# A change to a kernel

A Trainium2 kernel in raw Bass. Each change is traced through the code before it is run; then its result is given, and at the end why.

## The inputs

From the reference program:

~~~python
D_MODEL = 1024
BATCH = 1
SEQ = 256
DEPTH = 2
CHUNK = 64
N_A = DEPTH // 2
N_B = DEPTH - N_A
N_DENSE = (DEPTH + 1) // 2
N_MOE = DEPTH // 2
CONV_WIDTH = 31
HEAD_DIM = 64
N_HEADS = D_MODEL // HEAD_DIM
N_KV_HEADS = 4
GROUP = N_HEADS // N_KV_HEADS
WINDOW_CHUNKS = 2
NUM_BUCKETS = 32
MAX_DISTANCE = 128
D_FF = 2816
N_EXPERTS = 8
TOP_K = 2
D_FF_EXPERT = 3584
EPS = 1e-6
kernel_name = "yoco_conformer_swa_sink_moe"
_drawn_inputs = setup_inputs
def setup_inputs(seed: int = 0) -> dict:
    key = jax.random.key(seed)
    ks = jax.random.split(key, 32)
    f32 = jnp.float32
    def nrm(k, shape, fan_in):
        return jax.random.normal(k, shape, f32) * (fan_in ** -0.5)
    def gain(k, shape):
        return jnp.ones(shape, f32) + 0.01 * jax.random.normal(k, shape, f32)
    def small(k, shape, scale=0.01):
        return scale * jax.random.normal(k, shape, f32)
    D = D_MODEL
    return {
        "x": jax.random.normal(ks[0], (BATCH, SEQ, D), f32),
        "norm_mix_g": gain(ks[1], (DEPTH, D)),
        "norm_ffn_g": gain(ks[2], (DEPTH, D)),
        "conv_pw1_w": nrm(ks[3], (N_A, D, 2 * D), D),
        "conv_pw1_b": small(ks[4], (N_A, 2 * D)),
        "conv_dw_w": nrm(ks[5], (N_A, CONV_WIDTH, D), CONV_WIDTH),
        "conv_dw_b": small(ks[6], (N_A, D)),
        "conv_ln_g": gain(ks[7], (N_A, D)),
        "conv_ln_b": small(ks[8], (N_A, D)),
        "conv_pw2_w": nrm(ks[9], (N_A, D, D), D),
        "conv_pw2_b": small(ks[10], (N_A, D)),
        "kv_norm_g": gain(ks[11], (D,)),
        "w_k": nrm(ks[12], (D, N_KV_HEADS * HEAD_DIM), D),
        "w_v": nrm(ks[13], (D, N_KV_HEADS * HEAD_DIM), D),
        "w_q": nrm(ks[14], (N_B, D, N_HEADS * HEAD_DIM), D),
        "attn_sinks": small(ks[15], (N_B, N_HEADS), 0.5),
        "w_o": nrm(ks[16], (N_B, N_HEADS * HEAD_DIM, D), N_HEADS * HEAD_DIM),
        "rel_bias": small(ks[17], (NUM_BUCKETS, N_HEADS), 0.5),
        "ffd_w_gate": nrm(ks[18], (N_DENSE, D, D_FF), D),
        "ffd_w_up": nrm(ks[19], (N_DENSE, D, D_FF), D),
        "ffd_w_down": nrm(ks[20], (N_DENSE, D_FF, D), D_FF),
        "moe_router_w": nrm(ks[21], (N_MOE, D, N_EXPERTS), D),
        "moe_router_b": small(ks[22], (N_MOE, N_EXPERTS)),
        "moe_w_gate": nrm(ks[23], (N_MOE, N_EXPERTS, D, D_FF_EXPERT), D),
        "moe_w_up": nrm(ks[24], (N_MOE, N_EXPERTS, D, D_FF_EXPERT), D),
        "moe_w_down": nrm(ks[25], (N_MOE, N_EXPERTS, D_FF_EXPERT, D), D_FF_EXPERT),
        "final_norm_g": gain(ks[26], (D,)),
    }
def setup_inputs(seed=0):
    import zlib
    import numpy as np
    out = dict(_drawn_inputs(seed))
    spreads = {}
    factors = {'kv_norm_g': 8.0,
     'attn_sinks': 64.0,
     'final_norm_g': 31.468,
     'conv_ln_b': 2.895,
     'moe_router_b': 8.0}
    for name, (base, spread) in spreads.items():
        noise = np.random.default_rng([zlib.crc32(name.encode()), seed]).standard_normal(out[name].shape)
        drawn = base * np.exp(spread * noise) if base else spread * noise
        out[name] = __import__('jax').numpy.asarray(drawn.astype(out[name].dtype))
    for name, factor in factors.items():
        out[name] = (out[name] * factor).astype(out[name].dtype)
    return out
~~~

## The kernel

This version passes the check below. Parts that the changes do not touch are left out, as marked.

~~~python
import math
from contextlib import ExitStack
import numpy as np
import concourse.bass as bass
from concourse import mybir
P = 128
S = 256
D = 1024
TT = S // P
DC = D // P
HALF = 512
CONV = 31
CHUNK = 64
HEADS, KV_HEADS, HD = 16, 4, 64
GROUP = HEADS // KV_HEADS
BAND = 2 * CHUNK
# ... lines 17 to 30 left out
U_FFD = U_PW2 + PW2_UNITS
U_KV = U_FFD + FFD_UNITS
# ... lines 33 to 42 left out
CV_MIX0, CV_MIX1, CV_FFN0, CV_FFN1, CV_KV, CV_PW1B, CV_DWB, CV_LNG, CV_LNB, CV_ROWS = (0, 8, 16, 24, 32, 40, 56, 64, 72,
# ... lines 44 to 51 left out
def spread(ap, dim, n):
    shape = list(ap.shape)
    shape[dim] = n
    return ap.broadcast_to(shape)
# ... lines 56 to 76 left out
def trunk(nc, x, norm_mix_g, norm_ffn_g, conv_pw1_w, conv_pw1_b, conv_dw_w, conv_dw_b, conv_ln_g,
# ... lines 78 to 81 left out
    with ctx:
        def sb(name, shape, dt=F32):
            return ctx.enter_context(nc.sbuf_tensor(name, shape, dt))
        def sem(name):
            return ctx.enter_context(nc.semaphore(name))
# ... lines 87 to 101 left out
        prob = sb("prob", [P, 2, TT, GROUP, BAND])
        bias = sb("bias", [P, 2, TT, GROUP, BAND])
# ... lines 104 to 106 left out
        X = sb("X", [P, TT, D])
        R1 = sb("R1", [P, 2048])
        R2 = sb("R2", [P, DC * (S + CONV - 1)])
        R3 = sb("R3", [P, 3136])
        ident = sb("ident", [P, P])
        ones = sb("ones", [P, P])
# ... lines 113 to 117 left out
        rstd = sb("rstd", [P, 5, TT])
# ... lines 119 to 131 left out
        PB = [ctx.enter_context(nc.psum_tensor(f"bank{b}", [P, HALF], F32)) for b in range(8)]
# ... lines 133 to 135 left out
        hT = R1[:, :].rearrange("p (k s) -> p k s", k=DC)
        hTb = both[:, CHUNK:CHUNK + 2 * DC * S].rearrange("p (k a s) -> p k a s", k=DC, a=2)
        hTh, hTl = hTb[:, :, 0, :], hTb[:, :, 1, :]
# ... lines 139 to 146 left out
        vB = R1[:, 0:PE_CHUNKS * S].rearrange("p (k s) -> p k s", k=PE_CHUNKS)
        taps = prob[:, :, :, :, :].rearrange("p b t h k -> p (b t h) k")
        ln_std = R1[:, 1024:1280]
        ln_rstd = R1[:, 1280:1536]
        diag = R3[:, 2560:2816].rearrange("p (t c) -> p t c", t=TT)
# ... lines 152 to 157 left out
            return (qh[:, 0:2, :], ql[:, 0:2, :]) if i == FB - 1 else (facth, factl)
        fsil = R3[:, 0:1024].rearrange("p (b c) -> p b c", b=2)
        fact = R3[:, 1024:2048].rearrange("p (b j s) -> p b j s", b=2, j=2)
        frest = R2[:, 0:2048].rearrange("p (b a c s) -> p b a c s", b=2, a=2, c=2)
# ... lines 162 to 167 stand in the diff
        xgh = both[:, 2 * CHUNK + 2 * D:2 * CHUNK + 3 * D].rearrange("p (k s) -> p k s", k=DC)
        xgl = both[:, 2 * CHUNK + 3 * D:2 * CHUNK + 4 * D].rearrange("p (k s) -> p k s", k=DC)
        hn = prob[:, :, :, :, :].rearrange("p b t h k -> p b (t h k)")
        hnh = both[:, CHUNK:CHUNK + TT * D].rearrange("p (t d) -> p t d", t=TT)
# ... lines 172 to 208 left out
        consts = sem("consts")
        cv_T = sem("cv_T")
        cv_ready = sem("cv_ready")
        squares = sem("squares")
# ... lines 213 to 218 stand in the diff
        sig_ready = sem("sig_ready")
        glu_ready = sem("glu_ready")
        tap_act = sem("tap_act")
# ... lines 222 to 232 left out
        x_upd = sem("x_upd")
        dve = sem("dve_chain")
        fsil_ready = sem("fsil_ready")
        frest_ready = sem("frest_ready")
        fsum_ready = sem("fsum_ready")
        fact_ready = sem("fact_ready")
        k_evicted = sem("k_evicted")
        v_evicted = sem("v_evicted")
        kv_pads = sem("kv_pads")
        router_in = sem("router_in")
        scores_done = sem("scores_done")
        biased = sem("biased")
        nmax_ready = sem("nmax_ready")
# ... lines 246 to 320 left out
        def product_done(eng, n, later=0):
            if n < U_FFD:
                eng.wait_ge(units_used, n + 1)
            else:
                eng.wait_ge(halves_used, later * PASS_HALVES + half_no(n, 1) + 1)
# ... lines 326 to 339 left out
        def xT_bank(k):
            return PB[4 + k // 2][:, (k % 2) * S:(k % 2 + 1) * S]
        def own_bank(g):
            return 4 + 2 * (g % 2)
# ... lines 344 to 349 left out
        def _(sp):
# ... lines 351 to 357 left out
            for t in range(TT):
                sp.dma_start(X[:, t, :], x[0, t * P:(t + 1) * P, :]).then_inc(x_in[t], 16)
# ... lines 360 to 414 left out
            sp.dma_start(gF, spread(final_norm_g.rearrange("(a d) -> a d", a=1), 0, P)).then_inc(gf_in, 16)
            for t in range(TT):
                for half in range(2):
                    cols = slice(half * HALF, (half + 1) * HALF)
                    sp.wait_ge(final_ready, 2 * t + half + 1)
                    sp.dma_start(out[0, t * P:(t + 1) * P, cols], X[:, t, cols]).then_inc(stored, 16)
            sp.wait_ge(stored, 16 * 2 * TT)
        @block.gpsimd
        def _(pool):
            pool.memset(ident[:, :], 0.0).then_inc(consts, 1)
            pool.memset(ones[:, :], 1.0 / D).then_inc(consts, 1)
            pool.memset(mhalf[:, :], -0.5).then_inc(consts, 1)
            pool.memset(eps[:, :], EPS).then_inc(consts, 1)
            pool.memset(upad[:, :, 0:CONV - 1], 0.0).then_inc(consts, 1)
            pool.wait_ge(consts, 5)
            pool.affine_select(out=ident[:, :], in_=ident[:, :], compare_op=ALU.not_equal, fill=1.0, base=0,
                               pattern=[[-1, P]], channel_multiplier=1).then_inc(consts, 1)
            def root(n, t):
                pool.wait_ge(ms_ready, TT * n + t + 1)
                pool.tensor_tensor(rstd[:, n, t:t + 1], ms[:, n, t:t + 1], mhalf[:, t:t + 1],
# ... lines 435 to 438 left out
            pool.dma_start(pw2_bias, spread(conv_pw2_b, 0, P)).then_inc(pw2b_in, 16)
            pool.dma_start(sinks[:, :], spread(attn_sinks, 0, P)).then_inc(late_in, 16)
            pool.dma_start(rb[:, :], spread(moe_router_b, 0, P)).then_inc(late_in, 16)
            pool.dma_start(rw[:, :, :], moe_router_w[0].rearrange("(k p) e -> p k e", p=P)).then_inc(router_in, 16)
            pool.dma_start(gB[:, :], spread(norm_ffn_g[1:2, :], 0, P)).then_inc(router_in, 16)
            pool.wait_ge(bias_row, 1)
            pool.dma_start(scratch, spread(small[0:HEADS, 0:DELTAS].rearrange("h (a d) -> h a d", a=1), 1, CHUNK))\
# ... lines 446 to 449 left out
            pool.memset(ones[:, :], 1.0).then_inc(consts, 1)
            for t in range(TT):
                root(2, t)
            pool.wait_ge(xT_done, 3 * 4)
            pool.iota(iota_i, pattern=[[1, S]], base=0, channel_multiplier=0).then_inc(consts, 1)
            pool.iota(slot_i[:, :], pattern=[[-P, 2]], base=0, channel_multiplier=1).then_inc(slot_count, 1)
            pool.memset(tri, 1.0).then_inc(consts, 1)
            pool.wait_ge(consts, 9)
            pool.affine_select(out=tri, in_=tri, compare_op=ALU.is_gt, fill=0.0, base=0,
                               pattern=[[1, P]], channel_multiplier=-1).then_inc(consts, 1)
            pool.memset(KT[:, 0:CHUNK], 0.0).then_inc(kv_pads, 1)
            pool.memset(VB[0:64, 0, :], 0.0).then_inc(kv_pads, 1)
            pool.wait_ge(bias_out, 16)
            def load_bias(g):
                src = bass.AP(tensor=scratch.tensor, offset=GROUP * g * CHUNK * DELTAS + CHUNK - 1,
                              ap=[[DELTAS - 1, CHUNK], [CHUNK * DELTAS, GROUP], [1, BAND]])
                for r in range(2):
                    for t in range(TT):
                        pool.dma_start(bias[64 * r:64 * r + 64, g % 2, t, :, :], src).then_inc(bias_in[g], 16)
            def cut_bias(g):
                pool.wait_ge(bias_in[g], 64)
                pool.memset(bias[0:64, g % 2, 0, :, 0:CHUNK], -1e30).then_inc(bias_cut, 1)
# ... lines 472 to 475 left out
            for g in range(KV_HEADS):
                pool.wait_ge(rden_ready, g + 1)
                for t in range(TT):
                    pool.tensor_tensor(prob[:, g % 2, t], prob[:, g % 2, t],
# ... lines 480 to 486 stand in the diff
                pool.wait_ge(x_upd, B_X + 2 * (t + 1))
                pool.tensor_tensor(hn[:, t, :], X[:, t, :], gB[:, :], ALU.mult).then_inc(hn_ready, 1)
                root(3, t)
            pool.wait_ge(gains_ready, 1)
            for t in range(TT):
                pool.tensor_scalar(first[:, t, :], first[:, t, :], g1[:, t:t + 1], None, ALU.mult)
                ins = pool.tensor_scalar(second[:, t, :], second[:, t, :], g2[:, t:t + 1], None, ALU.mult)
            ins.then_inc(gate_step, 1)
            pool.wait_ge(gate_step, 1)
            pool.tensor_tensor(comb, first, second, ALU.add).then_inc(gate_step, 1)
# ... lines 497 to 500 left out
            for t in range(TT):
                pool.tensor_scalar(hn[:, t, :], hn[:, t, :], rstd[:, 3, t:t + 1], None, ALU.mult).then_inc(hn_scaled, 1)
# ... lines 503 to 505 left out
            for t, part in enumerate((0, 1, 0)):
                pool.dma_start(sum_rows[t * P:(t + 1) * P, :], X[:, part, :]).then_inc(sums_begun, 16)
# ... lines 508 to 511 left out
            with pool.Fori(0, final) as i:
                pool.wait_ge(idx_ready, i + 1)
                pool.tensor_tensor(row_seen[:, 0:1], spare_row[:, :], spare_row[:, :], ALU.add)
                pool.tensor_copy(row_now[:, :], row_next[:, :]).then_inc(idx_moved, 1)
                pool.wait_ge(idx_ready, i + 2)
                pool.tensor_tensor(row_seen[:, 1:2], spare_row[:, :], spare_row[:, :], ALU.add)
# ... lines 518 to 521 left out
                pool.tensor_tensor(row_seen[:, 2:3], spare_row[:, :], spare_row[:, :], ALU.add)
                pool.indirect_dma_start(out=sum_rows[:, :],
                                        out_offset=bass.IndirectOffsetOnAxis(ap=row_now[:, 0:1], axis=0),
                                        in_=y_rows[:, :], in_offset=None, compute_op=ALU.add).then_inc(y_added, 16)
                pool.wait_ge(y_added, 16 * i + 16)
            for t in range(TT):
                pool.dma_start(X[:, t, :], sum_rows[t * P:(t + 1) * P, :]).then_inc(x_back[t], 16)
# ... lines 529 to 531 left out
        def _(sa):
            vectors = [(CV_MIX0, norm_mix_g.rearrange("l (k p) -> (l k) p", p=P)),
                       (CV_FFN0, norm_ffn_g.rearrange("l (k p) -> (l k) p", p=P)),
                       (CV_KV, kv_norm_g.rearrange("(k p) -> k p", p=P)),
# ... lines 536 to 541 left out
            def norm_square(n, t, junk):
                if n == 0:
                    sa.wait_ge(x_in[t], 16)
                else:
                    sa.wait_ge(x_upd, 4 * (n - 1) + 2 * (t + 1))
                sa.activation(junk[:, t * D:(t + 1) * D], X[:, t, :], ACT.Square,
# ... lines 548 to 551 left out
            def norm_out(n, dst, gain):
                for k in (0, 1, 4, 5):
                    sa.wait_ge(xT_done, 4 * n + k // 2 + 1)
                    sa.mul(dst[:, k, :], xT_bank(k), cv[:, gain + k:gain + k + 1]).then_inc(hT_act, 1)
# ... lines 556 to 559 left out
            def make_taps(some):
                for m, (c, w) in some:
                    if m >= DIAGS:
                        sa.wait_ge(tap_used, m - DIAGS + 1)
                    sa.mul(taps[:, m % DIAGS, :], ident[:, :], dw[:, c, w:w + 1]).then_inc(tap_act, 1)
            for c in range(DC):
# ... lines 566 to 573 left out
                sa.activation(sig[:, c % 2, :], PB[2 + c // 2 % 2][:, (c % 2) * S:(c % 2 + 1) * S], ACT.Sigmoid,
                              bias=cv[:, CV_PW1B + DC + c:CV_PW1B + DC + c + 1]).then_inc(sig_ready, 1)
            def taps_to(c):
                return SHARED_TAPS + CONV * (c - DVE_CHUNKS)
            def conv_out(c):
                sa.wait_ge(tap_used, taps_to(c))
                sa.activation(v_chunk(c), PB[4 + c - DVE_CHUNKS][:, 0:S], ACT.Identity,
                              bias=cv[:, CV_DWB + c:CV_DWB + c + 1]).then_inc(v_act, 1)
# ... lines 582 to 594 left out
            for t in range(TT):
                sa.wait_ge(var_done, t + 1)
                sa.activation(ln_std[:, t * P:(t + 1) * P], PB[3 - t][:, 0:P], ACT.Sqrt,
                              bias=eps[:, 0:1]).then_inc(std_ready, 1)
            sa.activation(warm[:, 1:2], eps[:, 0:1], ACT.Silu).then_inc(tables, 1)
            for t in range(TT):
                for c in range(DC):
                    sa.wait_ge(vn_ready, 2 * t + (1 if c < DVE_CHUNKS else 2))
                    sa.activation(tokens(sq[:, c, :], t), tokens(v_chunk(c), t), ACT.Silu,
                                  bias=cv[:, CV_LNB + c:CV_LNB + c + 1],
                                  scale=cv[:, CV_LNG + c:CV_LNG + c + 1]).then_inc(s_ready, 1)
            def high_parts(n, later=0):
                for h in range(2):
# ... lines 608 to 611 left out
                    sa.copy(wh[:, place(n, h), :], ring_half(n, h)).then_inc(wh_ready, 1)
            def norm_high(n, dst, gain):
                for k in range(DC):
                    sa.wait_ge(xT_done, 4 * n + k // 2 + 1)
                    sa.mul(dst[:, k, :], xT_bank(k), cv[:, gain + k:gain + k + 1]).then_inc(h_high, 1)
            def fact_high(i):
                if 0 < i < FB - 1:
                    product_done(sa, dense_at["d", i - 1])
                sa.wait_ge(fact_ready, i + 1)
                sa.copy(fact_parts(i)[0], fact[:, i % 2]).then_inc(facth_ready, 1)
            high_parts(dense_at["g", 0])
            high_parts(dense_at["u", 0])
            norm_squares(1, R1)
            norm_high(1, hTh, CV_FFN0)
            for i in range(FB):
                product_done(sa, dense_at["g", i])
                if i >= 2:
                    sa.wait_ge(fact_ready, i - 1)
                for c in range(2):
                    sa.copy(frest[:, i % 2, 0, c, :], PB[4 + c][:, S:]).then_inc(frest_ready, 1)
# ... lines 632 to 634 left out
                product_done(sa, dense_at["u", i])
                for c in range(2):
                    sa.copy(frest[:, i % 2, 1, c, :], PB[6 + c][:, S:]).then_inc(frest_ready, 1)
                if 0 < i < FB - 1:
                    high_parts(dense_at["g", i + 1])
                fact_high(i)
                if i + 1 < FB:
# ... lines 642 to 661 stand in the diff
                sa.mul(QT[:, 2 * g:2 * g + 2, :], q_bank(g)[:, :], HD ** -0.5).then_inc(q_ready, 1)
            def exps(g):
                sa.wait_ge(nmax_ready, 2 * g + 1)
                for t in range(TT):
                    for r in range(GROUP):
                        sa.activation(prob[:, g % 2, t, r, :], prob[:, g % 2, t, r, :], ACT.Exp,
                                      bias=softm[:, g, 1, t, r:r + 1], accum_out=softm[:, g, 3, t, r:r + 1])
                sa.wait_ge(nmax_ready, 2 * g + 2)
                sa.activation(softm[:, g, 4], softm[:, g, 2], ACT.Exp).then_inc(exp_done, 1)
            def probs_T(g):
                for t in range(TT):
                    sa.wait_ge(pT_done, TT * g + t + 1)
                    sa.copy(probT[:, g % 2, t], PB[own_bank(g) + t][:, :]).then_inc(pT_act, 1)
# ... lines 675 to 693 left out
            def router_in_T(t):
                sa.wait_ge(hrT_done, t + 1)
                sa.copy(tokens(hrT[:, 0:4, :], t), PB[4 + 2 * t][:, :].rearrange("p (k s) -> p k s", k=4))\
                    .then_inc(hrT_act, 1)
            def token_high(t):
                sa.wait_ge(hn_ready, t + 1)
                sa.wait_ge(rstd_ready, 3 * TT + t + 1)
                sa.mul(hnh[:, t, :], hn[:, t, :], rstd[:, 3, t:t + 1]).then_inc(hnh_ready, 1)
            norm_square(3, 0, R1)
            router_in_T(0)
            norm_square(3, 1, R1)
# ... lines 705 to 710 left out
            def take_rows():
                for half in range(2):
                    sa.wait_ge(rows_done, half + 1)
                    sa.copy(xg_rows[:, half * HALF:(half + 1) * HALF], PB[5 + half][:, :]).then_inc(rows_ready, 1)
            def take_xg(i):
                for q in range(2):
                    sa.wait_ge(gathered, 2 * i + q + 1)
                    sa.copy(xgh[:, 4 * q:4 * q + 4, :], PB[5 + q][:, :].rearrange("p (k s) -> p k s", k=4))\
# ... lines 719 to 722 left out
            def silu(i, b):
                product_done(sa, expert_at["g", b, 1], i)
                sa.activation(act, PB[0][:, :], ACT.Silu).then_inc(sil_ready, 1)
            def act_high(i, b):
                sa.wait_ge(actT_done, i * EB + (b + 1))
                sa.copy(ath[:, :, :], PB[2][:, :].rearrange("p (j s) -> p j s", j=4)).then_inc(ath_ready, 1)
            def expert_pass(i, last):
# ... lines 730 to 736 left out
                sa.copy(gate_now[:, :], slot_sums[:, 2:3]).then_inc(gate_moved, 1)
                if last:
                    sa.wait_ge(place_done, 1)
                    sa.copy(placeT[:, :], PB[7][:, 0:S]).then_inc(place_ready, 1)
# ... lines 741 to 753 left out
                product_done(sa, expert_at["d", EB - 1, 1], i)
                for half in range(2):
                    cols = slice(half * HALF, (half + 1) * HALF)
                    if last:
                        sa.mul(yh[:, cols], PB[3 + half][:, :], gate_now[:, 0:1]).then_inc(y_high, 1)
                    else:
                        sa.mul(y_rows[:, cols], PB[3 + half][:, :], gate_now[:, 0:1]).then_inc(y_ready, 1)
# ... lines 761 to 772 left out
            for t in range(TT):
                sa.wait_ge(x_final, t + 1)
                sa.activation(R1[:, t * D:(t + 1) * D], X[:, t, :], ACT.Square,
                              accum_out=ss[:, 4, t:t + 1]).then_inc(squares, 1)
        @block.tensor
        def _(pe):
# ... lines 779 to 782 left out
            def keep_busy(bank, n):
                for _ in range(n):
                    pe.matmul(PB[bank][:, 0:P], ident[:, :], ident[:, :], start=True, stop=True)
            pe.wait_ge(consts, 6)
# ... lines 787 to 792 stand in the diff
                    for k in range(DC):
                        mm = pe.matmul(xT_bank(k)[:, t * P:(t + 1) * P], X[:, t, k * P:(k + 1) * P], diag[:, t, :],
                                       start=True, stop=True)
                        if t == TT - 1 and k % 2:
                            mm.then_inc(xT_done, 1)
            def h_ready(n, k):
                pe.wait_ge(hT_dve if k // 2 % 2 else hT_act, 4 * n + k // 4 * 2 + k % 2 + 1)
            norm_T(0)
            pe.wait_ge(taps_in, 32)
            for c in range(DC):
                mm = pe.transpose(PB[3][:, 32 * c:32 * c + CONV], rows[32:32 + CONV, c * P:(c + 1) * P],
                                  ident[32:32 + CONV, 32:32 + CONV])
# ... lines 805 to 824 left out
            def add_to_mean(chunks):
                for c in chunks:
# ... lines 827 to 830 left out
                    mm = pe.matmul(PB[7][:, 0:S], ones[:, :], v_chunk(c), start=(c == 0), stop=(c == DC - 1))
# ... lines 832 to 845 left out
            for t in range(TT):
                for c in range(DC):
                    pe.wait_ge(sq_ready, 2 * t + (1 if c < DVE_CHUNKS else 2))
                    mm = pe.matmul(PB[3 - t][:, 0:P], ones[:, :], tokens(sq[:, c, :], t), start=(c == 0),
# ... lines 850 to 873 left out
            def column_product(n, banks, act_parts, ready):
                for h in range(2):
                    split_done(pe, n, h)
                    for q in range(4):
                        k = 4 * h + q
                        ready(k)
                        for c in range(2):
                            mm = three_passes(banks(c), parts(n, h, slice(q * S + c * P, q * S + (c + 1) * P)),
# ... lines 882 to 884 left out
            def row_product(n, banks, act_parts, first, last):
# ... lines 886 to 888 left out
                for h, t in order:
                    if t == 0:
                        split_done(pe, n, h)
                    for half in range(2):
                        mm = three_passes(banks(t, half)[:, :],
                                          [a[:, h, t * P:(t + 1) * P] for a in act_parts],
                                          parts(n, h, slice(half * HALF, (half + 1) * HALF)),
# ... lines 896 to 900 left out
            def wide_product(n, banks, ready):
                for h in range(2):
                    split_done(pe, n, h)
                    for q in range(4):
                        k = 4 * h + q
                        ready(k)
                        for c in range(2):
                            wide, narrow = parts(n, h, slice(q * S + c * P, q * S + (c + 1) * P))
                            pe.matmul(banks[c][:, :], wide, hTb[:, k, :, :].rearrange("p a s -> p (a s)"),
                                      start=(k == 0), stop=False)
                            mm = pe.matmul(banks[c][:, 0:S], narrow, hTh[:, k, :], start=False, stop=(k == DC - 1))
                    mm.then_inc(halves_used, 1)
            norm_T(1)
# ... lines 914 to 923 left out
            def dense_out(i):
                pe.wait_ge(factl_ready, i + 1)
                if i == 0:
                    pe.wait_ge(x_upd, A_X)
                row_product(dense_at["d", i], x_bank, fact_parts(i), i == 0, i == FB - 1)
            dense_in(0)
            for i in range(1, FB):
# ... lines 931 to 941 stand in the diff
                        split_done(pe, U_KV + 1, k // 4)
                    mm = three_passes(PB[1][:, t * S:(t + 1) * S], (tokens(hTh[:, k, :], t), tokens(hTl[:, k, :], t)),
                                      parts(U_KV + 1, k // 4, slice(k % 4 * S, (k % 4 + 1) * S)),
                                      k == 0, k == DC - 1)
            mm.then_inc(halves_used, 2)
            def query_product(g):
                if g >= 2:
                    pe.wait_ge(q_ready, g - 1)
                elif g == 1:
                    pe.wait_ge(k_evicted, 4)
                def ready(k):
                    if g == 0:
                        pe.wait_ge(q_low, k + 1)
                column_product(U_Q + g, lambda c: q_bank(g)[:, c * S:(c + 1) * S], (qh, ql), ready)
            def scores(g):
                if g == 0:
                    pe.wait_ge(q_low, DC)
                    pe.wait_ge(k_evicted, 4)
                    pe.wait_ge(kv_pads, 2)
                pe.wait_ge(q_ready, g + 1)
                if g >= 2:
                    pe.wait_ge(o_ready, g - 1)
                for t in range(TT):
                    for c in range(2):
                        for r in range(GROUP):
                            q0, a = t * P + c * CHUNK, 64 * (r % 2)
                            at = (2 * t + r // 2) * BAND
                            mm = pe.matmul(PB[own_bank(g) + r % 2][64 * c:64 * c + 64, at:at + BAND],
# ... lines 970 to 972 left out
            def values(g):
                for t in range(TT):
                    pe.wait_ge(prob_ready, TT * g + t + 1)
# ... lines 976 to 982 stand in the diff
                    pairs = probT[:, g % 2, t].rearrange("p (j r) q -> p r j q", r=2)
                    for r in range(2):
                        for c in range(2):
                            mm = pe.matmul(o[64 * r:64 * r + 64, :, c * CHUNK:(c + 1) * CHUNK],
                                           VB[:, 2 * t + c, g * HD:(g + 1) * HD],
                                           pairs[:, r, :, c * CHUNK:(c + 1) * CHUNK], start=True, stop=True)
                mm.then_inc(pv_done, 1)
# ... lines 990 to 996 stand in the diff
            query_product(0)
            query_product(1)
            scores(0)
# ... lines 1000 to 1012 left out
            for t in range(TT):
                pe.wait_ge(x_upd, B_X + 2 * (t + 1))
                for k in range(DC):
                    mm = pe.transpose(PB[4 + 2 * t + k // 4][:, k % 4 * P:(k % 4 + 1) * P], X[:, t, k * P:(k + 1) * P],
                                      ident[:, :])
# ... lines 1018 to 1030 left out
            pe.wait_ge(consts, 10)
            pe.matmul(PB[2][:, 0:E], tri, mask[:, 0, :], start=True, stop=True)
            pe.matmul(PB[2][:, E:2 * E], tri, mask[:, 1, :], start=True, stop=False)
            pe.matmul(PB[2][:, E:2 * E], ones[:, :], mask[:, 0, :], start=False, stop=True).then_inc(rank_done, 1)
            pe.matmul(PB[3][:, 0:E], ones[:, :], mask[:, 0, :], start=True, stop=False)
            pe.matmul(PB[3][:, 0:E], ones[:, :], mask[:, 1, :], start=False, stop=True).then_inc(counts_done, 1)
# ... lines 1037 to 1155 left out
        def _(ve):
# ... lines 1157 to 1167 left out
            def scale_diag(n, t):
                root_done(n, t)
                ve.tensor_scalar(diag[:, t, :], ident[:, :], rstd[:, n, t:t + 1], None, ALU.mult)\
                    .then_inc(diag_ready, 1)
            def norm_out(n, dst, gain):
                for k in (2, 3, 6, 7):
                    ve.wait_ge(xT_done, 4 * n + k // 2 + 1)
                    ve.tensor_scalar(dst[:, k, :], xT_bank(k), cv[:, gain + k:gain + k + 1], None, ALU.mult)\
                        .then_inc(hT_dve, 1)
            def add_mix(n, t):
# ... lines 1178 to 1181 left out
                for half in range(2):
                    xs = X[:, t, half * HALF:(half + 1) * HALF]
                    ve.tensor_tensor(xs, x_bank(t, half)[:, :], xs, ALU.add).then_inc(x_upd, 1)
# ... lines 1185 to 1188 left out
            ve.wait_ge(consts, 6)
# ... lines 1190 to 1199 left out
            ve.wait_ge(xT_done, 4)
            for t in range(TT):
                ve.tensor_tensor(X[:, t, :], X[:, t, :], pw2_bias, ALU.add).then_inc(x_biased, 1)
            ve.wait_ge(cv_ready, 2)
            def glu(c):
                ve.wait_ge(sig_ready, c + 1)
                ve.scalar_tensor_tensor(out=upad[:, c, CONV - 1:], in0=PB[c // 2 % 2][:, (c % 2) * S:(c % 2 + 1) * S],
                                        scalar=cv[:, CV_PW1B + c:CV_PW1B + c + 1], in1=sig[:, c % 2, :],
                                        op0=ALU.add, op1=ALU.mult).then_inc(glu_ready, 1)
# ... lines 1209 to 1245 left out
            for t in range(TT):
# ... lines 1247 to 1250 left out
                ve.tensor_tensor(tokens(vA, t), tokens(vA, t), spread(r, 1, DVE_CHUNKS), ALU.mult)\
                    .then_inc(vn_ready, 1)
                ve.tensor_tensor(tokens(vB, t), tokens(vB, t), spread(r, 1, PE_CHUNKS), ALU.mult)\
# ... lines 1254 to 1260 left out
            def norm_low(high_part, low_part, gain):
                for k in range(DC):
                    if k % 2 == 0:
                        norm_parts[0] += 2
                        ve.wait_ge(h_high, norm_parts[0])
                    ve.scalar_tensor_tensor(out=low_part[:, k, :], in0=xT_bank(k), scalar=cv[:, gain + k:gain + k + 1],
                                            in1=high_part[:, k, :].bitcast(F32), op0=ALU.mult,
                                            op1=ALU.subtract).then_inc(h_low, 1)
            ve.wait_ge(router_in, 32)
            ve.tensor_tensor(rw[:, :, :], rw[:, :, :],
                             spread(cv[:, CV_FFN1:CV_FFN1 + DC].rearrange("p (k a) -> p k a", a=1), 2, E),
                             ALU.mult).then_inc(rwg_ready, 1)
            ve.wait_ge(late_in, 32)
            ve.tensor_scalar(nsinks[:, :], sinks[:, :], -1.0, None, ALU.mult).then_inc(nsinks_ready, 1)
# ... lines 1275 to 1281 left out
            norm_low(hTh, hTl, CV_FFN0)
            for i in range(FB):
                product_done(ve, dense_at["g", i])
                for c in range(2):
                    ve.wait_ge(frest_ready, 4 * i + c + 1)
                    ins = ve.tensor_tensor(fsil[:, i % 2, c * S:(c + 1) * S], PB[4 + c][:, 0:S], frest[:, i % 2, 0, c, :],
                                           ALU.add)
                ins.then_inc(fsum_ready, 1)
                low_parts(dense_at["d", i - 1] if i else dense_at["g", 1])
                product_done(ve, dense_at["u", i])
                for c in range(2):
                    ve.wait_ge(frest_ready, 4 * i + 2 + c + 1)
                    link(ve.tensor_tensor(fact[:, i % 2, c, :], PB[6 + c][:, 0:S], frest[:, i % 2, 1, c, :], ALU.add))
                ve.wait_ge(fsil_ready, i + 1)
                ve.tensor_tensor(fact[:, i % 2].rearrange("p j s -> p (j s)"),
                                 fact[:, i % 2].rearrange("p j s -> p (j s)"), fsil[:, i % 2, :],
                                 ALU.mult).then_inc(fact_ready, 1)
# ... lines 1299 to 1302 left out
                    .then_inc(factl_ready, 1)
                if i + 1 < FB:
                    low_parts(dense_at["u", i + 1])
            low_parts(dense_at["d", FB - 1])
# ... lines 1307 to 1315 stand in the diff
                    ve.wait_ge(q_high, k + 2)
                ve.scalar_tensor_tensor(out=ql[:, k, :], in0=xT_bank(k), scalar=cv[:, CV_MIX1 + k:CV_MIX1 + k + 1],
                                        in1=qh[:, k, :].bitcast(F32), op0=ALU.mult, op1=ALU.subtract)\
# ... lines 1319 to 1331 stand in the diff
            ve.wait_ge(nsinks_ready, 1)
            ve.wait_ge(consts, 8)
            ve.wait_ge(slot_count, 1)
            link(ve.tensor_copy(slot_no[:, :], slot_i[:, :]))
            link(ve.tensor_scalar(spare_row[:, :], slot_no[:, 0:1], float(S), None, ALU.add))
            link(ve.memset(token_cols[:, :, 1:2], 1.0))
            for t in range(TT):
                link(ve.tensor_scalar(token_cols[:, t, 0:1], slot_no[:, 0:1], float(t * P - S), None, ALU.add))
            link(ve.tensor_scalar(slot_no[:, 1:2], slot_no[:, 0:1], -1.0, None, ALU.mult))
# ... lines 1341 to 1344 left out
            def softmax_front(g):
                ve.wait_ge(bias_in[g], 64)
                ve.wait_ge(bias_cut, g + 1)
                ve.wait_ge(scores_done, g + 1)
# ... lines 1349 to 1358 stand in the diff
                ve.scalar_tensor_tensor(out=softm[:, g, 1], in0=softm[:, g, 0], scalar=-1.0, in1=nsk, op0=ALU.mult,
                                        op1=ALU.min).then_inc(nmax_ready, 1)
                ve.wait_ge(nmax_ready, 2 * g + 1)
                ve.tensor_tensor(softm[:, g, 2], softm[:, g, 1], sk, ALU.add).then_inc(nmax_ready, 1)
            def softmax_sum(g):
                ve.wait_ge(exp_done, g + 1)
                link(ve.tensor_tensor(softm[:, g, 3], softm[:, g, 3], softm[:, g, 4], ALU.add))
                ve.reciprocal(softm[:, g, 5], softm[:, g, 3]).then_inc(rden_ready, 1)
            def heads_out(g):
                ve.wait_ge(pv_done, g + 1)
                o = PB[own_bank(g)][:, :].rearrange("p (t j q) -> p t j q", t=TT, j=2)
                hi = hTh[:, 2 * g:2 * g + 2, :].rearrange("p j (t q) -> p t j q", t=TT)
                lo = hTl[:, 2 * g:2 * g + 2, :].rearrange("p j (t q) -> p t j q", t=TT)
# ... lines 1372 to 1399 left out
            def token_low(t):
                ve.wait_ge(hnh_ready, t + 1)
                ve.scalar_tensor_tensor(out=hnl[:, t, :], in0=hn[:, t, :], scalar=rstd[:, 3, t:t + 1],
                                        in1=hnh[:, t, :].bitcast(F32), op0=ALU.mult,
                                        op1=ALU.subtract).then_inc(hnl_ready, 1)
            def choose(t):
                root_done(3, t)
                ve.wait_ge(logits_done, t + 1)
                link(ve.scalar_tensor_tensor(out=logit[:, t, :], in0=PB[t][:, 0:E], scalar=rstd[:, 3, t:t + 1],
                                             in1=rb[:, :], op0=ALU.mult, op1=ALU.add))
# ... lines 1410 to 1420 left out
            ve.tensor_tensor(mask, first, second, ALU.add).then_inc(mask_ready, 1)
# ... lines 1422 to 1435 left out
            ve.tensor_tensor(g2, gexp, g1, ALU.mult).then_inc(gains_ready, 1)
# ... lines 1437 to 1445 left out
            def take_rows(i):
# ... lines 1447 to 1449 left out
                ve.scalar_tensor_tensor(out=slot_sums[:, 3:4], in0=slot_sums[:, 1:2], scalar=slot_no[:, 1:2],
                                        in1=slot_sums[:, 0:1], op0=ALU.mult, op1=ALU.add).then_inc(row_step, 1)
                ve.wait_ge(row_step, 2 * i + 2)
                ve.tensor_tensor(row_next[:, :], slot_sums[:, 3:4], spare_row[:, :], ALU.add).then_inc(idx_ready, 1)
# ... lines 1454 to 1481 left out
            def gate_up(i, b):
                ve.wait_ge(sil_ready, i * EB + (b + 1))
                product_done(ve, expert_at["u", b, 1], i)
                ve.tensor_tensor(act, PB[1][:, :], act, ALU.mult).then_inc(act_ready, 1)
            def add_share(t, banks):
                ve.wait_ge(x_back[t], 16)
                for half in range(2):
                    ve.wait_ge(o_done, 2 * t + half + 1)
                    xs = X[:, t, half * HALF:(half + 1) * HALF]
                    ve.tensor_tensor(xs, PB[banks[half]][:, :], xs, ALU.add).then_inc(o_added, 1)
# ... lines 1492 to 1536 left out
            def final_scale(t, half):
                cols = slice(half * HALF, (half + 1) * HALF)
                root_done(4, t)
                ve.scalar_tensor_tensor(out=X[:, t, cols], in0=X[:, t, cols], scalar=rstd[:, 4, t:t + 1],
                                        in1=gF[:, cols], op0=ALU.mult, op1=ALU.mult).then_inc(final_ready, 1)
# ... lines 1542 to 1552 left out
    half, exact = BUCKETS // 2, BUCKETS // 4
# ... lines 1554 to 1575 left out
~~~

## The check

Each version is built for the chip and then run in the instruction-level simulator with its race detector on. The run must end, and the outputs must be finite and agree with the reference within bounds. A version can fail by a data race, a semaphore race, a deadlock, NaN or inf, wrong values, a read of memory that it has not written, or a refusal by the build. The simulator fills memory that was never written with NaN and refuses most reads of bytes that still belong to an earlier tile.

## Change 1, to the kernel above

~~~diff
--- before.py
+++ after.py
@@ -162,6 +162,7 @@
         QT = R2[:, 0:2048].rearrange("p (k s) -> p k s", k=DC)
         KT = R3[:, 0:CHUNK + KV_HEADS * S]
         KTg = KT[:, CHUNK:].rearrange("p (j a s) -> p j a s", j=2, a=2)
+        row2 = R1[:, 0:S].rearrange("p (a s) -> p a s", a=1)
         VB = R3[:, 1088:2112].rearrange("p (c d) -> p c d", c=4)
         probT = R1[:, :].rearrange("p (b t h q) -> p b t h q", b=2, t=TT, h=GROUP)
         softm = small[:, 0:192].rearrange("p (g v t h) -> p g v t h", g=KV_HEADS, v=6, t=TT)
@@ -213,6 +214,8 @@
         ms_ready = sem("ms_ready")
         rstd_ready = sem("rstd_ready")
         diag_ready = sem("diag_ready")
+        row_made = sem("row_made")
+        row_scale = sem("row_scale")
         xT_done = sem("xT_done")
         hT_act = sem("hT_act")
         hT_dve = sem("hT_dve")
@@ -480,7 +483,7 @@
                                        spread(softm[:, g, 5, t, :].rearrange("p (h a) -> p h a", a=1), 2, BAND),
                                        ALU.mult).then_inc(prob_ready, 1)
                 if g < 2:
-                    pool.wait_ge(biased, 2 * g + 2)
+                    pool.wait_ge(biased, 4 * g + 4)
                     load_bias(g + 2)
                     cut_bias(g + 2)
             for t in range(TT):
@@ -642,20 +645,22 @@
                     high_parts(dense_at["u", i + 1])
             high_parts(dense_at["d", FB - 1])
             high_parts(U_KV)
+            norm_high(2, hTh, CV_KV)
             norm_squares(2, R1)
-            norm_high(2, hTh, CV_KV)
             high_parts(U_KV + 1)
             for k in range(DC):
                 if k % 2 == 0:
                     sa.wait_ge(h_low, DC + k + 2)
                 sa.mul(qh[:, k, :], xT_bank(k), cv[:, CV_MIX1 + k:CV_MIX1 + k + 1]).then_inc(q_high, 1)
             high_parts(U_Q)
-            product_done(sa, U_KV)
+            sa.wait_ge(row_made, 1)
+            sa.copy(row2[:, 0, :], PB[2][:, 0:S]).then_inc(row_scale, 1)
             for a in range(2):
-                sa.copy(KTg[64 * a:64 * a + 64, :, 1, :],
-                        PB[0][64:128, :].rearrange("p (j s) -> p j s", j=2)).then_inc(k_evicted, 1)
+                sa.wait_ge(k_evicted, a + 1)
+                sa.copy(KTg[64 - 64 * a:128 - 64 * a, :, a, :], KTg[64 * a:64 * a + 64, :, a, :]).then_inc(k_evicted, 1)
             sa.wait_ge(v_evicted, 3)
-            sa.copy(VB[:, 1:4:2, :], PB[1][:, :].rearrange("p (c d) -> p c d", c=2)).then_inc(v_evicted, 1)
+            for t in range(TT):
+                sa.mul(VB[:, 2 * t + 1, :], PB[1][:, t * S:(t + 1) * S], rstd[:, 2, t:t + 1]).then_inc(v_evicted, 1)
             high_parts(U_Q + 1)
             def queries(g):
                 product_done(sa, U_Q + g)
@@ -787,6 +792,19 @@
             keep_busy(1, 17)
             pe.wait_ge(params_in, 16 * 7)
             pe.transpose(PB[0][:, 0:CV_ROWS], cvrows, ident[0:CV_ROWS, 0:CV_ROWS]).then_inc(cv_T, 1)
+            def raw_T(n, t, done):
+                for half in range(2):
+                    pe.wait_ge(x_upd, 4 * (n - 1) + 2 * t + half + 1)
+                    for k in range(4 * half, 4 * half + 4):
+                        mm = pe.transpose(xT_bank(k)[:, t * P:(t + 1) * P], X[:, t, k * P:(k + 1) * P], ident[:, :])
+                        if done is not None and k % 2:
+                            mm.then_inc(done, 1)
+            def scale_row(n):
+                pe.wait_ge(diag_ready, TT * n + TT)
+                pe.wait_ge(consts, 7)
+                for t in range(TT):
+                    mm = pe.matmul(PB[0 if n == 1 else 2][:, t * P:(t + 1) * P], ones[:, :], diag[:, t, :], start=True, stop=True)
+                mm.then_inc(row_made, 1)
             def norm_T(n):
                 for t in range(TT):
                     pe.wait_ge(diag_ready, TT * n + t + 1)
@@ -931,11 +949,13 @@
                 dense_in(i)
                 dense_out(i - 1)
             dense_out(FB - 1)
-            norm_T(2)
+            raw_T(2, 0, None)
+            raw_T(2, 1, xT_done)
             pe.wait_ge(x_upd, B_X)
             def kv_input(k):
                 pe.wait_ge(h_low, DC + k + 1)
             column_product(U_KV, lambda j: PB[0][:, j * S:(j + 1) * S], (hTh, hTl), kv_input)
+            scale_row(2)
             for t in range(TT):
                 for k in range(DC):
                     if t == 0 and k % 4 == 0:
@@ -976,7 +996,7 @@
                     for r in range(GROUP):
                         mm = pe.transpose(PB[own_bank(g) + t][:, r * P:(r + 1) * P], prob[:, g % 2, t, r, :], ident[:, :])
                     mm.then_inc(pT_done, 1)
-                pe.wait_ge(v_evicted, 4)
+                pe.wait_ge(v_evicted, 5)
                 for t in range(TT):
                     pe.wait_ge(pT_act, TT * g + t + 1)
                     o = PB[own_bank(g)][:, t * S:(t + 1) * S].rearrange("p (j q) -> p j q", j=2)
@@ -990,7 +1010,7 @@
             def out_product(j):
                 if j == 0:
                     pe.wait_ge(q_ready, KV_HEADS)
-                    pe.wait_ge(v_evicted, 4)
+                    pe.wait_ge(v_evicted, 5)
                 pe.wait_ge(o_ready, j + 1)
                 row_product(U_O + j, x_bank, (hTh[:, 2 * j:2 * j + 2, :], hTl[:, 2 * j:2 * j + 2, :]), j == 0,
                             j == O_UNITS - 1)
@@ -1307,9 +1327,10 @@
             low_parts(U_KV)
             for t in range(TT):
                 add_mix(2, t)
+            norm_low(hTh, hTl, CV_KV)
+            for t in range(TT):
                 mean_square(2, t)
                 scale_diag(2, t)
-            norm_low(hTh, hTl, CV_KV)
             low_parts(U_KV + 1)
             for k in range(DC):
                 if k % 2 == 0:
@@ -1319,13 +1340,15 @@
                     .then_inc(q_low, 1)
             low_parts(U_Q)
             product_done(ve, U_KV)
+            ve.wait_ge(row_scale, 1)
             for a in range(2):
-                ve.tensor_copy(KTg[64 * a:64 * a + 64, :, 0, :],
-                               PB[0][0:64, :].rearrange("p (j s) -> p j s", j=2)).then_inc(k_evicted, 1)
+                at = slice(64 * a, 64 * a + 64)
+                ve.tensor_tensor(KTg[at, :, a, :], PB[0][at, :].rearrange("p (j s) -> p j s", j=2),
+                                 spread(row2[at], 1, 2), ALU.mult).then_inc(k_evicted, 1)
             product_done(ve, U_KV + 1)
-            ve.tensor_copy(VB[64:128, 0, :], PB[1][0:64, 0:S]).then_inc(v_evicted, 1)
-            ve.tensor_copy(VB[0:64, 2, :], PB[1][64:128, 0:S]).then_inc(v_evicted, 1)
-            ve.tensor_copy(VB[64:128, 2, :], PB[1][0:64, S:2 * S]).then_inc(v_evicted, 1)
+            for out_at, b, in_at, t in ((64, 0, 0, 0), (0, 2, 64, 0), (64, 2, 0, 1)):
+                ve.tensor_scalar(VB[out_at:out_at + 64, b, :], PB[1][in_at:in_at + 64, t * S:(t + 1) * S],
+                                 rstd[in_at:in_at + 64, 2, t:t + 1], None, ALU.mult).then_inc(v_evicted, 1)
             low_parts(U_Q + 1)
             low_parts(U_Q + 2)
             ve.wait_ge(bias_out, 16)
@@ -1349,10 +1372,12 @@
                 if g >= 2:
                     ve.wait_ge(pT_done, TT * (g - 1))
                 for r in range(2):
-                    ve.tensor_tensor(prob[:, g % 2, :, r::2, :],
-                                     PB[own_bank(g) + r][:, :].rearrange("p (t h k) -> p t h k", t=TT, h=2),
-                                     bias[:, g % 2, :, r::2, :], ALU.add).then_inc(biased, 1)
-                ve.wait_ge(biased, 2 * g + 2)
+                    raw = PB[own_bank(g) + r][:, :].rearrange("p (t h k) -> p t h k", t=TT, h=2)
+                    for t in range(TT):
+                        ve.scalar_tensor_tensor(out=prob[:, g % 2, t, r::2, :], in0=raw[:, t], scalar=rstd[:, 2, t:t + 1],
+                                                in1=bias[:, g % 2, t, r::2, :], op0=ALU.mult,
+                                                op1=ALU.add).then_inc(biased, 1)
+                ve.wait_ge(biased, 4 * g + 4)
                 link(ve.tensor_reduce(softm[:, g, 0], prob[:, g % 2], AX.X, ALU.max))
                 nsk = spread(nsinks[:, GROUP * g:GROUP * g + GROUP].rearrange("p (a h) -> p a h", a=1), 1, TT)
                 sk = spread(sinks[:, GROUP * g:GROUP * g + GROUP].rearrange("p (a h) -> p a h", a=1), 1, TT)
~~~

### Trace

1. Hunks in order.
- `row2` is a new [P,1,256] view of `R1[:, 0:S]`, the bytes that also hold `hT`, `probT` and the Square junk.
- Two new semaphores, `row_made` and `row_scale`.
- Pool waits `biased` at `4g+4` in place of `2g+2`.
- ScalarE: `norm_high(2)` moves before `norm_squares(2, R1)`. PB[2] is copied to `row2`. The K copies become SBUF to SBUF inside `KTg`, each behind a `k_evicted` wait. The V copy becomes two `sa.mul` by `rstd`.
- TensorE: new `raw_T` and `scale_row`. `norm_T(2)` becomes two `raw_T` calls, `scale_row(2)` follows the K product, and `v_evicted` waits go from 4 to 5.
- VectorE: `norm_low` moves ahead of the mean square. K is evicted with a multiply by `row2`, V with a multiply by `rstd`. The score bias step becomes four instructions per group.

2. Does the algebra hold? The hidden state is now gain times raw X transposed, without rstd. K needs a factor per column: `ones` (1.0 after the seventh `consts`) times `diag` puts rstd of token s in column s of every partition of PB[2], and `pe.wait_ge(consts, 7)` selects the later value of `ones`. V has tokens on partitions, so `rstd[in_at:in_at+64, 2, t]` is the matching scalar. Scores land at partition `64*c` + i for token t*128+64c+i, so `rstd[:, 2, t:t+1]` fits the query. Values are consistent.

3. Shapes. `row2[at]` is [64,1,256], and `spread(..., 1, 2)` gives [64,2,256] against PB[0][at] seen as [64,2,256]. In the K product partitions 0:64 hold head 2j and 64:128 head 2j+1; the old code put PB[0][0:64] in parity 0 and PB[0][64:128] in parity 1, and so does the new. Each VectorE instruction has one PSUM tensor input, and GpSimd gains no PSUM operand. All legal.

4. Counts. `raw_T(2, 0, None)` adds nothing; `raw_T(2, 1, xT_done)` increments at k = 1, 3, 5, 7, four in all, so `xT_done` reaches 12 as before. Its waits for n=2 are x_upd 5, 6 for t=0 and 7, 8 for t=1, the formula that `norm_square` uses. `biased` gains 2*2 = 4 per group, so `4g+4` agrees on VectorE and Pool. `v_evicted` is 3 from VectorE plus 2 from ScalarE, which is 5.

5. Is there a cycle? ScalarE's `norm_high(2)` needs `xT_done`, which needs only `x_upd`; VectorE's `norm_low` needs `h_high`. Afterwards squares, mean squares, Pool's `root(2, t)` and `diag_ready` follow. TensorE reaches `scale_row` after the K product, which needs `h_low`, already given. VectorE waits `row_scale`, ScalarE waits `row_made`. No cycle appears in the printed lines.

6. Does `row2` collide in R1? The Square junk of the same engine covers these bytes, but `row_made` descends from `diag_ready`, then rstd, then ms, then `squares`, so the junk writes are complete. The later `probT` write comes after the group 0 softmax on VectorE, past its reads of `row2`. Closed.

7. Pool's `wait_ge(xT_done, 3 * 4)` formerly meant that `diag` had been consumed and the squares had finished. It now fires before `diag` for norm 2 need exist. Pool then writes `iota_i`, `tri`, the KT pad and the VB pad. KT pad is R3[0:64] and VB is R3[1088:2112], clear of `diag` at 2560:2816. The lines that place `iota_i` and `tri` are left out, so this stays open.

8. PB[2]: `scale_row(2)` writes it after `pe.wait_ge(x_upd, B_X)`, so the dense adds have read it. ScalarE reads it after `row_made`. `query_product(0)` waits `q_low` and `split_done`, and VectorE's increments for both precede its `row_scale` wait, so a `q_bank(0)` equal to PB[2] would be unordered against the copy. The line of `q_bank` is left out; no guess is made.

9. Now `k_evicted`, with numbers. VectorE's loop:
`ve.tensor_tensor(KTg[at, :, a, :], ...).then_inc(k_evicted, 1)` for a = 0, then a = 1. Call these V0 (writes partitions 0:64, parity 0) and V1 (writes 64:128, parity 1).
ScalarE's loop: `sa.wait_ge(k_evicted, a + 1)`, then `sa.copy(KTg[64 - 64 * a:128 - 64 * a, :, a, :], KTg[64 * a:64 * a + 64, :, a, :]).then_inc(k_evicted, 1)`. Call these S0 and S1.
S0 waits for 1. Only V0 can make it, since VectorE's queue is in order and S0 comes after the wait. S0 reads KTg[0:64, :, 0], what V0 wrote. Sound.
S1 waits for 2. The candidates for the second increment are V1 and S0 itself, for S0 also does `.then_inc(k_evicted, 1)` on the same semaphore. After V0 the count is 1; S0 starts, and V1 runs beside it on another engine.

10. Does anything order V1 before S1 otherwise? Between S0 and S1 the only ScalarE instruction is the wait for 2. VectorE's next signals, on `v_evicted`, are awaited by ScalarE only after S1. If S0 completes first, count 2 comes from V0 and S0, and S1 reads KTg[64:128, :, 1, :] while V1 is still writing it. V0 and V1 each handle 512 elements per partition from PSUM, S0 512 from SBUF, so the durations are of one order and give no guarantee. The Trainium skill's architecture page says that the engines run in parallel and synchronize only through semaphores, so nothing else supplies the order.

11. Was the passing code open to this? There, ScalarE waited on `product_done`, not on `k_evicted`, and readers wait for 4, the full total of both engines, which is unambiguous. The partial wait is new. `v_evicted` differs too: `sa.wait_ge(v_evicted, 3)` precedes any ScalarE increment, so all three come from VectorE.

12. Remaining places. PB[1] is read by VectorE then ScalarE, serialized by the wait for 3. PB[4..7], before `raw_T` writes them, were last read by ScalarE copies that VectorE awaited through `frest_ready` before its x_upd adds. ScalarE's read of `rstd` is ordered behind VectorE's `root_done` through `v_evicted`. All closed.

13. Weighing. The one fault certain from printed lines is the wait for `k_evicted` at 2, which S0's own increment or V1's can meet. It holds in every schedule as a matter of ordering, and it also leaves V1's write and S1's read of KTg unordered, a data race by consequence. The open points in steps 7 and 8 would be data races and rest on unseen lines. The forecast is that the race detector reports a semaphore race on `k_evicted`.

Verdict before the run: it fails with a semaphore race (chance of passing: 7 in 100).

### Result

The version failed with a semaphore race.

~~~text
SemaphoreRace: Activation (I-1594) waits for semaphore $162 k_evicted >= 2, which can be met by DVE (I-7472) (incremented it to 2) and also by Activation (I-1592) (incremented it to 3): on hardware the wait may pass after either.
~~~

## Trying a fix

Steps 9 and 10 found this. DVE I-7472 is V1, raising `k_evicted` to 2; Activation I-1592 is S0, raising it to 3; I-1594 waits for 2 ahead of S1. A repair can make VectorE's two increments the only ones counted; then the wait for 2 belongs before both copies.

~~~diff
--- before.py
+++ after.py
@@ -656,6 +656,6 @@
             sa.wait_ge(row_made, 1)
             sa.copy(row2[:, 0, :], PB[2][:, 0:S]).then_inc(row_scale, 1)
+            sa.wait_ge(k_evicted, 2)
             for a in range(2):
-                sa.wait_ge(k_evicted, a + 1)
                 sa.copy(KTg[64 - 64 * a:128 - 64 * a, :, a, :], KTg[64 * a:64 * a + 64, :, a, :]).then_inc(k_evicted, 1)
             sa.wait_ge(v_evicted, 3)
~~~

With the wait ahead of S0, neither ScalarE copy can supply a counted increment, and V0 and V1 have both finished before either read. VectorE waits for nothing from S0 there, so no cycle arises, and readers still reach 4. The `v_evicted` wait for 3 counts VectorE alone. The remaining risks are the unseen bank of `q_bank(0)` against PB[2] and the unseen places of `iota_i` and `tri` against `diag`; either could show as a data race, but a pass is likelier. Chance of passing: 80 in 100.

The patched version passed the check.

The pass confirms that a wait for 2 ahead of both ScalarE copies removes the ambiguity: only VectorE can supply the counted increments. The patch cures the fault but adds more order than needed: S0 reads only what V0 wrote and now waits for V1 too, so their overlap is given up. The try says that the wait for 2 belongs before both copies, but that is one repair and not the only one: with a semaphore that VectorE alone increments, S0 could wait for 1 and S1 for 2, as long as the readers of `KTg` still wait for all four writes. The forecast's risks over `q_bank(0)`, `iota_i` and `tri` rested on left-out lines, and no race was reported there. The patched version was not run on a chip.

## Why change 1 failed

The message names a wait that increments of two engines can meet. Such a wait is refused, unless the increment left uncounted is ordered after the wait or after the counted ones. Neither held between S0 and V1. Before the change both engines also incremented `k_evicted`, but the printed waits asked for the whole total, and ScalarE's copies waited on `product_done(sa, U_KV)`. A chip could be harmed (not run): S1 could copy `KTg[64:128, :, 1, :]` before V1 had written it.

The trace in hindsight. Steps 9 and 10 decided it, and both hold.

Step 12 is false in "were last read by ScalarE copies": VectorE's adds read `PB[4 + c][:, 0:S]` and `PB[6 + c][:, 0:S]` after waiting for `frest_ready`. The closing survives, since those adds precede the `x_upd` adds on VectorE's queue. Step 4 is inexact in "the formula that `norm_square` uses": that formula gives only 6 and 8, the second half of each `t`; the counts that step 4 lists for `raw_T` are right.

Steps 7 and 8 left doubts on unprinted lines (`iota_i`, `tri`, `q_bank`). The patched version leaves those lines alone and passed, so the simulator reported no race there; the chip is not run. Step 6 leans on unprinted bodies of `mean_square` and `root_done`.

To carry over. When a change adds a wait for part of a semaphore's total, list every increment that can bring it to that value, including the waiting engine's own earlier ones. A count shared by two engines that was sound for a wait on the full total need not be sound for a partial one.
